# A change to a kernel

A Trainium2 kernel in raw Bass. Each change is traced through the code before it is run; then its result is given, and at the end why.

## The inputs

From the reference program:

~~~python
D_MODEL = 1024
BATCH = 1
SEQ = 2048
DEPTH = 2
DEC_BATCH = 1
DEC_SEQ = 32
PAST_LEN = 512
CHUNK = 64
EPS = 1e-6
H_A = 4
DK_A = 64
DV_A = 128
GATE_RANK_A = 16
GATE_NORM_A = 16.0
W_A = H_A * DV_A
H_B = 8
KVH_B = 2
G_B = H_B // KVH_B
HD_B = 64
W_B = H_B * HD_B
WINDOW = 128
WINDOW_CHUNKS = WINDOW // CHUNK
N_BUCKETS = 32
MAX_DISTANCE = 128
D_INNER_C = 2 * D_MODEL
P_C = 64
H_C = D_INNER_C // P_C
G_C = 4
HPG_C = H_C // G_C
N_C = 128
CONV_W = 4
CONV_DIM = D_INNER_C + 2 * G_C * N_C
N_AB = (DEPTH + 1) // 2
N_CL = DEPTH // 2
SPLIT_AB = (H_A * DK_A, H_A * DK_A, W_A, GATE_RANK_A, W_A, W_B, KVH_B * HD_B, KVH_B * HD_B, W_B)
D_IN_AB = 2 * H_A * DK_A + 2 * W_A + GATE_RANK_A + 2 * W_B + 2 * KVH_B * HD_B
SPLIT_C = (D_INNER_C, CONV_DIM, H_C)
D_IN_C = D_INNER_C + CONV_DIM + H_C
kernel_name = 'hybrid_gla_swa_ssd_stream_step'
F32 = jnp.float32
_drawn_inputs = setup_inputs
def setup_inputs(seed: int = 0) -> dict:
    key = jax.random.key(seed)
    ks = jax.random.split(key, 32)
    def nrm(i, shape, scale):
        return jax.random.normal(ks[i], shape, F32) * scale
    win_rows = min(WINDOW, PAST_LEN)
    dt0 = jnp.exp(jax.random.uniform(ks[20], (N_CL, H_C), F32) * (math.log(0.1) - math.log(0.001)) + math.log(0.001))
    dt_bias = dt0 + jnp.log(-jnp.expm1(-dt0))
    return {
        'x_prompt': nrm(0, (BATCH, SEQ, D_MODEL), 1.0),
        'x_sample': nrm(1, (DEC_BATCH, DEC_SEQ, D_MODEL), 1.0),
        'cache_swa_k': nrm(2, (N_AB, DEC_BATCH, win_rows, KVH_B, HD_B), 1.0),
        'cache_swa_v': nrm(3, (N_AB, DEC_BATCH, win_rows, KVH_B, HD_B), 1.0),
        'state_gla': nrm(4, (N_AB, DEC_BATCH, H_A, DK_A, DV_A), 0.5),
        'state_ssd': nrm(5, (N_CL, DEC_BATCH, H_C, P_C, N_C), 0.5),
        'state_conv': nrm(6, (N_CL, DEC_BATCH, CONV_W - 1, CONV_DIM), 1.0),
        'rms_g': 1.0 + nrm(7, (DEPTH, D_MODEL), 0.02),
        'w_in_ab': nrm(8, (N_AB, D_MODEL, D_IN_AB), D_MODEL ** -0.5),
        'w_gate_up_a': nrm(9, (N_AB, GATE_RANK_A, H_A * DK_A), GATE_RANK_A ** -0.5),
        'b_gate_a': nrm(10, (N_AB, H_A * DK_A), 0.1),
        'g_out_a': 1.0 + nrm(11, (N_AB, DV_A), 0.02),
        'g_q_b': 1.0 + nrm(12, (N_AB, HD_B), 0.02),
        'g_k_b': 1.0 + nrm(13, (N_AB, HD_B), 0.02),
        'sink_b': nrm(14, (N_AB, H_B), 0.5),
        'rel_bias': nrm(15, (N_BUCKETS, H_B), 0.5),
        'w_out_ab': nrm(16, (N_AB, W_A + W_B, D_MODEL), (W_A + W_B) ** -0.5),
        'w_in_c': nrm(17, (N_CL, D_MODEL, D_IN_C), D_MODEL ** -0.5),
        'conv_w_c': nrm(18, (N_CL, CONV_W, CONV_DIM), CONV_W ** -0.5),
        'conv_b_c': nrm(19, (N_CL, CONV_DIM), 0.02),
        'dt_bias_c': dt_bias,
        'a_log_c': jnp.log(jax.random.uniform(ks[21], (N_CL, H_C), F32, 1.0, 16.0)),
        'd_skip_c': 1.0 + nrm(22, (N_CL, H_C), 0.1),
        'g_y_c': 1.0 + nrm(23, (N_CL, D_INNER_C), 0.02),
        'w_out_c': nrm(24, (N_CL, D_INNER_C, D_MODEL), D_INNER_C ** -0.5),
    }
def setup_inputs(seed=0):
    import zlib
    import numpy as np
    out = dict(_drawn_inputs(seed))
    spreads = {}
    factors = {'g_out_a': 4.422, 'g_q_b': 8.0, 'g_k_b': 2.836, 'sink_b': 8.0, 'g_y_c': 4.055}
    for name, (base, spread) in spreads.items():
        noise = np.random.default_rng([zlib.crc32(name.encode()), seed]).standard_normal(out[name].shape)
        drawn = base * np.exp(spread * noise) if base else spread * noise
        out[name] = jnp.asarray(drawn.astype(out[name].dtype))
    for name, factor in factors.items():
        out[name] = (out[name] * factor).astype(out[name].dtype)
    return out
~~~

## The kernel

This version passes the check below. Parts that the changes do not touch are left out, as marked.

~~~python
from contextlib import ExitStack
import numpy as np
import concourse.bass as bass
from concourse import mybir
ALU = mybir.AluOpType
ACT = mybir.ActivationFunctionType
AX = mybir.AxisListType
F32 = mybir.dt.float32
U32 = mybir.dt.uint32
P = 128
DM = 1024
KT = DM // P
SEQ, DEC = 2048, 32
NT = 1 + SEQ // P
EPS = 1e-6
HA, DK, DV, RANK = 4, 64, 128, 16
HB, KVH, HD = 8, 2, 64
NBUCK, WIN = 32, 128
GC, HPG, PC, NC, HC = 4, 8, 64, 128, 32
DI = 2048
GW = DI // GC
CONV = DI + 2 * GC * NC
CT = CONV // P
# ... lines 24 to 40 left out
V_RMS0, V_RMS1, V_BG, V_GO, V_GQ, V_CB, V_GY = 0, 8, 16, 18, 19, 20, 44
V_ROWS = 60
def names(nc, phase, text):
    return {n: nc.alloc_semaphore(f"{phase}_{n}") for n in text.split()}
# ... lines 45 to 47 left out
class Chain:
    def __init__(self, eng, sem):
        self.eng, self.sem, self.base, self.k = eng, sem, 0, 0
    def tile(self, t):
        if not isinstance(t, int) or t > 0:
            if not hasattr(self, "per"):
                self.per = self.k
            self.base = t * self.per
        self.k = 0
# ... lines 57 to 60 left out
def prev(eng, sem, t, n=1):
    if not isinstance(t, int) or t > 0:
        eng.wait_ge(sem, n * t)
def bc(ap, n):
    a, b = ap.shape
    return ap.unsqueeze(2).to_broadcast([a, b, n])
def program(nc, a, o):
    ctx = ExitStack()
    with ctx:
        psum = [ctx.enter_context(nc.psum_tensor(f"bank{i}", [P, 512], F32)) for i in range(8)]
        def sb(name, shape, stack=ctx):
            return stack.enter_context(nc.sbuf_tensor(name, shape, F32))
        c = {}
        c["ident"] = sb("ident", [P, P])
        c["causal"] = sb("causal", [P, P])
        c["vec"] = sb("vec", [P, V_ROWS])
        c["convw"] = sb("convw", [P, TAPS * CT])
        c["convs"] = sb("convs", [P, 3 * CT])
# ... lines 79 to 81 left out
        c["dskip"] = sb("dskip", [P, HC])
# ... lines 83 to 88 left out
        d["hT"] = nc.dram_tensor("h1T", [NT, P, KT * P], F32).ap()
        d["dtok"] = nc.dram_tensor("dtok", [NT, P, 2 * HC], F32).ap()
        d["acT"] = nc.dram_tensor("acT", [NT, HC, P], F32).ap()
        d["yT"] = nc.dram_tensor("yT", [NT, P, DI // P, P], F32).ap()
# ... lines 93 to 100 left out
def setup(nc, a, c, d, w, psum):
    with ExitStack() as ctx:
        def sb(name, shape):
            return ctx.enter_context(nc.sbuf_tensor(name, shape, F32))
        rows = sb("rows", [V_ROWS, P])
# ... lines 106 to 118 left out
        def _(sp):
            r128 = "(r p) -> r p"
            for dst, src in (
# ... lines 122 to 139 left out
                (c["ident"][:, :], a["c_ident"]),
                (c["causal"][:, :], a["c_causal"]),
                (c["ones"][:, :], a["c_ones"]),
            ):
                sp.dma_start(dst, src).then_inc(s["params_in"], 16)
# ... lines 145 to 151 left out
        def _(dve):
            dve.wait_ge(s["params_in"], 16 * n_in)
            nc.vector.tensor_copy(trep[:, :, :], bc(table[:, :], P)).then_inc(s["table_spread"], 1)
            for h in range(HB):
                dve.wait_ge(s["offsets_full"], h + 1)
                nc.vector.tensor_copy(frep[:, h, :], psum[h][:, 0:REL]).then_inc(s["offsets_copied"], 1)
# ... lines 158 to 163 stand in the diff
            nc.vector.tensor_tensor(w["bias"][:, :, :], w["bias"][:, :, :],
                                    band[:, :].unsqueeze(1).to_broadcast([P, HB, 2 * P]), ALU.add).then_inc(s["set_dve"], 1)
            dve.wait_ge(s["set_dve"], 1)
            nc.vector.tensor_copy(w["bprev"][:, :, :], w["bias"][:, :, 0:P])
            dve.wait_ge(s["cols_copied"], 1)
            nc.vector.tensor_scalar(c["vec"][:, V_GQ:V_GQ + 1], c["vec"][:, V_GQ:V_GQ + 1], HD ** -0.5, None, ALU.mult)
        @block.scalar
        def _(act):
            act.wait_ge(s["params_in"], 16 * n_in)
            nc.scalar.activation(c["acol"][:, :], alog[:, :], ACT.Exp).then_inc(s["exp_a"], 1)
        @block.tensor
        def _(pe):
# ... lines 176 to 179 left out
            for k, (src, n) in enumerate(((rows, V_ROWS), (wrows, TAPS * CT), (srows, 3 * CT))):
                pe.wait_ge(s["offsets_copied"], k + 1)
                nc.tensor.transpose(psum[k][:, 0:n], src[:, :], c["ident"][0:n, 0:n]).then_inc(s["cols_full"], 1)
    return s
def layer_ab(nc, a, o, c, d, w, psum, ctx):
    def sb(name, shape):
        return ctx.enter_context(nc.sbuf_tensor(name, shape, F32))
# ... lines 187 to 193 left out
    hT = sb("hT", [P, KT, P])
# ... lines 195 to 219 left out
    st = sb("st", [P, 64])
    st2 = sb("st2", [P, 64])
    st3 = sb("st3", [P, 32])
    S = [sb("S_sample", [P, 2, DV]), sb("S_prompt", [P, 2, DV])]
# ... lines 224 to 226 left out
    dtok = sb("dtok_t", [P, 2 * HC])
    with ExitStack() as stack:
# ... lines 229 to 248 left out
        def rows(t):
            return DEC if is_sample(t) else P
        def steps(eng, start, step, end):
            start()
            step(0, True)
            with eng.Fori(1, NT - 2) as t:
                step(t, True)
            step(NT - 2, False)
            end()
# ... lines 258 to 295 left out
            def step(t, more):
                if more:
                    load_x(t + 2, xp[t + 1])
                residual(t, a["x_sample"][0] if is_sample(t) else xp[t - 1])
                stores(t)
            def end():
                step(NT - 1, False)
# ... lines 303 to 320 left out
                pool.sem_inc(s["pool_step"], 1)
                nc.gpsimd.tensor_copy(kz[:, :, :, 0:P], kz[:, :, :, P:2 * P]).then_inc(s["kv_shifted"], 1)
                pool.wait_ge(s["sc_added"], 4 * t + 4)
                pool.sem_inc(s["pool_step"], 1)
# ... lines 325 to 329 left out
                pool.sem_inc(s["pool_step"], 1)
# ... lines 331 to 335 left out
        def _(act):
# ... lines 337 to 378 left out
            def softmax(t):
# ... lines 380 to 383 left out
                for h in range(HB):
                    ins = A(sc[0:R, h, 0:nk], sc[0:R, h, 0:nk], ACT.Exp, bias=st2[0:R, 8 + h:9 + h],
                            accum_out=st2[0:R, 16 + h:17 + h])
# ... lines 387 to 400 left out
            def norm_x1(t):
                R = rows(t)
                cn.tile(t)
# ... lines 404 to 414 left out
            def time_step(t):
# ... lines 416 to 421 left out
                A(dtw[:, 1, 0:R], dtw[:, 1, 0:R], ACT.Ln, bias=1.0).then_inc(s["dt_ln"], 1)
            def q_squares(t):
                R = rows(t)
                act.wait_ge(s["qb_full"], t + 1)
                A(qn[0:R, :], B_QB[0:R, :], ACT.Square).then_inc(s["qb_sq"], 1)
            def window_in(t):
# ... lines 428 to 430 left out
                A(sqk[0:R, :], B_KV[0:R, 0:P], ACT.Square).then_inc(s["kv_sq"], 1)
# ... lines 432 to 434 left out
                A(vcur[0:R, :], B_KV[0:R, P:2 * P], ACT.Copy).then_inc(s["v_copied"], 1)
                act.wait_ge(s["qb_var"], t + 1)
                cq(A(st[0:R, 34:44], st[0:R, 24:34], ACT.Ln))
                A(st[0:R, 44:54], st[0:R, 34:44], ACT.Exp, scale=-0.5).then_inc(s["qb_ln"], 1)
                act.wait_ge(s["zb_full"], t + 1)
                A(zb[0:R, :], B_ZB[0:R, :], ACT.Exp, scale=-1.0).then_inc(s["zb_exp"], 1)
            def gla_core(t):
# ... lines 442 to 444 left out
                A(kd[0:R, :, :], B_KD[0:R, 0:2 * P].rearrange("p (j k) -> p j k", j=2), ACT.Copy).then_inc(s["kd_copied"], 1)
                act.wait_ge(s["o_full"], t + 1)
                for h in range(HA):
                    ins = A(sc[0:R, 0, 0:DV], B_O[0:R, h * DV:(h + 1) * DV], ACT.Square, accum_out=st[0:R, 8 + h:9 + h])
# ... lines 449 to 452 left out
                co(A(st[0:R, 16:20], st[0:R, 12:16], ACT.Ln))
                A(st[0:R, 20:24], st[0:R, 16:20], ACT.Exp, scale=-0.5).then_inc(s["o_ln"], 1)
                act.wait_ge(s["ktr_full"], t + 1)
                kp = B_KT[:, 0:KVH * P].rearrange("p (j r) -> p j r", j=KVH)
# ... lines 457 to 462 stand in the diff
                A(kz[HD:P, :, 1, 0:P], psum[7][HD:P, 0:KVH * P].rearrange("p (j r) -> p j r", j=KVH), ACT.Copy).then_inc(s["kcache_kept"], 1)
                norm_x(0)
                gate_low(0)
                gla_in(0)
# ... lines 467 to 470 left out
            def step(t, more):
# ... lines 472 to 482 left out
            def end():
                softmax(NT - 1)
                window_out(NT - 1)
                norm_x1(NT - 1)
                time_step(NT - 1)
            steps(act, start, step, end)
        @block.vector
        def _(dve):
            V = nc.vector
            cx, cg, cz, co, cq, ck, cb, cm, cd, cn, cdt = (Chain(dve, x) for x in (
# ... lines 493 to 563 left out
            def window_out(t):
# ... lines 565 to 577 left out
                for half in range(2):
                    dve.wait_ge(s["pv_full"], 2 * t + half + 1)
                    zh = zb[0:R, 256 * half:256 * half + 256].rearrange("p (h v) -> p h v", h=4)
# ... lines 581 to 705 left out
            def end():
                scores(NT - 1)
                turned_oa(NT - 1)
                window_out(NT - 1)
                norm_x1(NT - 1)
                turned_x1(NT - 1)
                time_step(NT - 1)
                time_step_tok(NT - 1)
            steps(dve, start, step, end)
        @block.tensor
        def _(pe):
# ... lines 717 to 811 left out
            def gate(t):
                prev(pe, s["x1_made"], t)
                project(B_ZB, 512, ZB, rows(t), s["zb_full"])
            def cores(t):
# ... lines 816 to 855 left out
                for pr in range(4):
# ... lines 857 to 861 left out
                    M(out[:, :, 0:nk], qT[:, pr, 0:R], kz[:, pr // 2, :, 0:nk], start=True, stop=True).then_inc(s["sc_full"], 1)
# ... lines 863 to 866 left out
            def start():
# ... lines 868 to 878 left out
                gate(0)
                turn_x(1)
                cores(0)
            def step(t, more):
# ... lines 883 to 888 left out
                gate(t + 1)
# ... lines 890 to 892 left out
            def end():
                window_out(NT - 1)
                layer1_in(NT - 1)
                time_step(NT - 1)
            steps(pe, start, step, end)
    return s
def layer_c(nc, a, o, c, d, psum):
    with ExitStack() as ctx:
# ... lines 901 to 912 stand in the diff
        bt = sb("b_tok", [P, P])
# ... lines 914 to 919 stand in the diff
        yT = sb("yT_t", [P, 4, P])
        ST = sb("ST", [P, GW])
        s0 = sb("s0", [P, 4, NC])
        srow = sb("srow", [P, 4, NC])
# ... lines 924 to 973 stand in the diff
            def first_state(g):
# ... lines 975 to 1013 stand in the diff
                        copy(c["tails"][:, 0, :, ct:ct + hi - lo].rearrange("p j c -> p c j"), ub[:, lo:hi, R:R + 3])
# ... lines 1015 to 1203 stand in the diff
        def sb(name, shape):
            return ctx.enter_context(nc.sbuf_tensor(name, shape, F32))
        w = sb("wout_c", [P, DI // P, DM])
        yT = [sb(f"yT_in{i}", [P, DI // P, P]) for i in range(2)]
        x1 = [sb(f"x1_in{i}", [P, DM]) for i in range(2)]
        tl = [sb(f"tail{i}", [3 * CT, P]) for i in range(2)]
# ... lines 1210 to 1216 left out
        def _(sp):
            wv = a["w_out_c"][0].rearrange("(k p) n -> p k n", p=P)
            def load(t, i, R=P):
                if not isinstance(t, int) or t > 1:
                    sp.wait_ge(sum_out[i], 8 * nth(t - 2, i))
                sp.dma_start(yT[i][:, :, 0:R], d["yT"][t][:, :, 0:R]).then_inc(y_in[i], 16)
                sp.dma_start(x1[i][0:R, :], d["x1"][t][0:R, :]).then_inc(y_in[i], 16)
            def store(t, i, dst, R=P):
                sp.wait_ge(s["sum_made"], 2 * t + 2)
                sp.dma_start(dst, x1[i][0:R, :]).then_inc(sum_out[i], 16)
# ... lines 1227 to 1245 left out
        def over_tiles(eng, tile):
            tile(0, 0, DEC)
            with eng.Fori(1, NT, 2) as t:
                tile(t, 1, P)
                tile(t + 1, 0, P)
# ... lines 1251 to 1255 left out
            def tile(t, i, R):
                dve.wait_ge(y_in[i], 16 * nth(t, i))
                for n in range(2):
                    dve.wait_ge(s["sum_full"], 2 * t + n + 1)
                    nc.vector.tensor_tensor(x1[i][0:R, 512 * n:512 * n + 512], x1[i][0:R, 512 * n:512 * n + 512],
                                            psum[2 * i + n][0:R, :], ALU.add).then_inc(s["sum_made"], 1)
# ... lines 1262 to 1267 left out
            def tile(t, i, R):
                pe.wait_ge(y_in[i], 16 * nth(t, i))
                if not isinstance(t, int) or t > 1:
                    pe.wait_ge(s["sum_made"], 2 * t - 2)
                for n in range(2):
                    for k in range(DI // P):
                        ins = nc.tensor.matmul(psum[2 * i + n][0:R, :], yT[i][:, k, 0:R], w[:, k, 512 * n:512 * n + 512],
                                               start=(k == 0), stop=(k == DI // P - 1))
                    ins.then_inc(s["sum_full"], 1)
# ... lines 1277 to 1285 left out
def constants():
    q, k = np.arange(P), np.arange(2 * P)
    n = 2 * P - 1 - np.arange(REL)
    half, exact = NBUCK // 2, NBUCK // 4
# ... lines 1290 to 1308 left out
    ins = {n: nc.dram_tensor(f"in_{n}", v.shape, F32, kind="ExternalInput").ap() for n, v in arrays.items()}
# ... lines 1310 to 1313 left out
~~~

## The check

Each version is built for the chip and then run in the instruction-level simulator with its race detector on. The run must end, and the outputs must be finite and agree with the reference within bounds. A version can fail by a data race, a semaphore race, a deadlock, NaN or inf, wrong values, a read of memory that it has not written, or a refusal by the build. The simulator fills memory that was never written with NaN and refuses most reads of bytes that still belong to an earlier tile.

## Change 1, to the kernel above

~~~diff
--- before.py
+++ after.py
@@ -158,6 +158,9 @@
             for k, (dst, n) in enumerate(((c["vec"], V_ROWS), (c["convw"], TAPS * CT), (c["convs"], 3 * CT))):
                 dve.wait_ge(s["cols_full"], k + 1)
                 nc.vector.tensor_copy(dst[:, :], psum[k][:, 0:n]).then_inc(s["cols_copied"], 1)
+            dve.wait_ge(s["cols_copied"], 3)
+            nc.vector.tensor_scalar(c["convw"][:, :], c["convw"][:, :], 0.5, None, ALU.mult)
+            nc.vector.tensor_scalar(c["vec"][:, V_CB:V_CB + CT], c["vec"][:, V_CB:V_CB + CT], 0.5, None, ALU.mult)
             dve.wait_ge(s["exp_a"], 1)
             nc.vector.tensor_scalar(c["acol"][:, :], c["acol"][:, :], -1.0, None, ALU.mult)
             dve.wait_ge(s["bias_in"], 16)
@@ -457,6 +460,7 @@
                 A(kz[0:HD, :, 0, P:P + R], kp[0:HD, :, 0:R], ACT.Copy)
                 A(kz[HD:P, :, 1, P:P + R], kp[HD:P, :, 0:R], ACT.Copy).then_inc(s["kz_made"], 1)
             def start():
+                act.preload_act_table_set("natural_log_exp_and_others")
                 act.wait_ge(s["init0"], 5)
                 act.wait_ge(s["kcache_full"], 1)
                 A(kz[0:HD, :, 0, 0:P], psum[7][0:HD, 0:KVH * P].rearrange("p (j r) -> p j r", j=KVH), ACT.Copy)
@@ -901,12 +905,12 @@
         def sb(name, shape):
             return ctx.enter_context(nc.sbuf_tensor(name, shape, F32))
         wg = [sb(f"w_group{i}", [P, KT, CG]) for i in range(2)]
-        hT = sb("hT_c", [P, KT, P])
+        hT = [sb(f"hT_c{i}", [P, KT, P]) for i in range(2)]
         acb = sb("acb", [P, HPG, P])
         dtk = sb("dtk", [P, 2 * HPG])
         ub = sb("u", [P, 6, 3 + P])
         acc = sb("conv_acc", [P, 6, P])
-        sig = sb("conv_sig", [P, 6, P])
+        th = sb("conv_tanh", [P, 6, P])
         ed = sb("ed", [P, HPG, P])
         mt = sb("mt", [P, HPG, P])
         cbm = sb("cbm", [P, P])
@@ -914,6 +918,8 @@
         xdt = sb("xdt", [P, GW])
         xw = sb("xw", [P, GW])
         xd = sb("xd", [P, GW])
+        zh = sb("z_half", [P, GW])
+        zt = sb("z_tanh", [P, GW])
         zs = sb("zs", [P, GW])
         yb = sb("yb", [P, GW])
         yn = sb("yn", [P, GW])
@@ -924,50 +930,62 @@
         eac = sb("eac", [P, HPG])
         eal = sb("eal", [P, HPG])
         st = sb("st_c", [P, 8])
-        s = names(nc, "c", """w_in0 w_in1 h_in ac_in s0_in act_chain dve_chain pool_chain pool_step tail_set
-            xbc_full u_made conv0_made conv_made sig_exp xc_made z_full z_exp
-            ed_made e_made xtr_full btr_full bt_made cb_full cbm_made m_made xdt_made xw_made eac_made
-            inter_full intra_full intra_used sup_full st_new
+        s = names(nc, "c", """w_in0 w_in1 h_in0 h_in1 ac_in s0_in act_norm dve_conv dve_y dve_w dve_norm pool_chain pool_step tail_set
+            xbc0_full xbc1_full u0_made u1_made conv0_made conv_made x_tanh xc_made z_full z_taken zs_made
+            ed_made e_made xtr_full bt_made cb_full cbm_made m_made xdt_made xd_made xw_made eac_made
+            inter_full inter_used intra_full intra_used sup_full st_new
             yb_made y_sq y_var y_ln y_rstd yn_made ytr_full yT_made y_out
             s0_full exp_full srow_made state_out""")
         block = ctx.enter_context(nc.Block())
-        def rows(t):
-            return DEC if isinstance(t, int) and t == 0 else P
-        def st_before(g, t):
-            return 19 * g + (1 if isinstance(t, int) and t == 0 else t + 2)
-        def over_tiles(eng, tile, before=None, between=None, after=None):
+        (B_X, B_BC, B_Z, B_YT, B_XT, B_CB, B_INTER, B_INTRA, B_SUP, B_STATE) = (
+            psum[0], psum[1], psum[2], psum[3], psum[4], psum[5], psum[6], (psum[7], psum[5]), psum[4], psum[3])
+        class Unit:
+            def __init__(self, g, t, odd=0):
+                self.g, self.t, self.u = g, t, NT * g + t
+                self.sample = isinstance(t, int) and t == 0
+                self.last = isinstance(t, int) and t == NT - 1
+                self.R = DEC if self.sample else P
+                self.buf = (g + (t if isinstance(t, int) else odd)) % 2
+                self.st_before = 19 * g + (1 if self.sample else t + 2)
+                self.nth2 = self.u + 2 - self.buf
+        def done(eng, sem, x, n=1):
+            if x is not None:
+                eng.wait_ge(sem, n * (x.u + 1))
+        def steps(eng, start, step, end):
+            start(Unit(0, 0))
             for g in range(GC):
-                if before:
-                    before(g)
-                tile(g, 0)
-                if between:
-                    between(g)
-                with eng.Fori(1, NT) as t:
-                    tile(g, t)
-                if after:
-                    after(g)
+                step(Unit(g, 0), Unit(g, 1), Unit(g - 1, NT - 1) if g else None)
+                step(Unit(g, 1), Unit(g, 2), Unit(g, 0))
+                with eng.Fori(2, NT - 3, 2) as t:
+                    for i in range(2):
+                        step(Unit(g, t + i, i), Unit(g, t + i + 1, i + 1), Unit(g, t + i - 1, i + 1))
+                for t in range(NT - 3, NT - 1):
+                    step(Unit(g, t), Unit(g, t + 1), Unit(g, t - 1))
+                step(Unit(g, NT - 1), Unit(g + 1, 0) if g + 1 < GC else None, Unit(g, NT - 2))
+            end(Unit(GC - 1, NT - 1))
         @block.sync
         def _(sp):
             def weights(g):
                 wv = a["w_in_c"][0].rearrange("(k p) n -> p k n", p=P)
                 if g >= 2:
                     sp.wait_ge(s["z_full"], NT * (g - 1))
+                    sp.wait_ge(s["xbc1_full"], NT * (g - 1))
                 for dst, src, n in ((0, ZC + g * GW, GW), (GW, XC + g * GW, GW), (2 * GW, BC + g * NC, NC), (2 * GW + NC, CC + g * NC, NC)):
                     sp.dma_start(wg[g % 2][:, :, dst:dst + n], wv[:, :, src:src + n]).then_inc(
                         (s["w_in0"], s["w_in1"])[g % 2], 16)
-            def load(g, t):
-                R, u = rows(t), NT * g + t
-                prev(sp, s["z_full"], u)
-                sp.dma_start(hT[:, :, 0:R], d["hT"][t].rearrange("p (k r) -> p k r", k=KT)[:, :, 0:R]).then_inc(s["h_in"], 16)
-                prev(sp, s["ed_made"], u)
-                prev(sp, s["eac_made"], u)
-                prev(sp, s["xdt_made"], u)
-                sp.dma_start(acb[:, :, 0:R], d["acT"][t][g * HPG:(g + 1) * HPG, 0:R].partition_broadcast(P)).then_inc(s["ac_in"], 16)
-                sp.dma_start(dtk[0:R, :], d["dtok"][t][0:R, 2 * HPG * g:2 * HPG * (g + 1)]).then_inc(s["ac_in"], 16)
-            def store(g, t):
-                R, u = rows(t), NT * g + t
-                sp.wait_ge(s["yT_made"], u + 1)
-                sp.dma_start(d["yT"][t][:, 4 * g:4 * g + 4, 0:R], yT[:, :, 0:R]).then_inc(s["y_out"], 16)
+            def load_h(x, before):
+                done(sp, s["xbc1_full"], before)
+                sp.dma_start(hT[x.buf][:, :, 0:x.R], d["hT"][x.t].rearrange("p (k r) -> p k r", k=KT)[:, :, 0:x.R]).then_inc(
+                    (s["h_in0"], s["h_in1"])[x.buf], 16)
+            def load_ac(x, before):
+                done(sp, s["ed_made"], before)
+                done(sp, s["eac_made"], before)
+                done(sp, s["xdt_made"], before)
+                sp.dma_start(acb[:, :, 0:x.R], d["acT"][x.t][x.g * HPG:(x.g + 1) * HPG, 0:x.R].partition_broadcast(P)).then_inc(s["ac_in"], 16)
+                sp.dma_start(dtk[0:x.R, :], d["dtok"][x.t][0:x.R, 2 * HPG * x.g:2 * HPG * (x.g + 1)]).then_inc(s["ac_in"], 16)
+            def store(x):
+                done(sp, s["yT_made"], x)
+                sp.dma_start(d["yT"][x.t][:, 4 * x.g:4 * x.g + 4, 0:x.R], yT[:, :, 0:x.R]).then_inc(s["y_out"], 16)
             def state(g, k, dst):
                 sp.wait_ge(s["srow_made"], 2 * g + k + 1)
                 sp.dma_start(dst[0, 0, g * HPG:(g + 1) * HPG].rearrange("(q h) p n -> (h p) q n", h=2), srow[:, :, :]).then_inc(s["state_out"], 16)
@@ -975,39 +993,40 @@
                 if g:
                     sp.wait_ge(s["s0_full"], g)
                 sp.dma_start(s0[:, :, :], a["state_ssd"][0, 0, g * HPG:(g + 1) * HPG].rearrange("(q h) p n -> (h p) q n", h=2)).then_inc(s["s0_in"], 16)
-            first_state(0)
-            load(0, 0)
-            weights(0)
-            weights(1)
-            for g in range(GC):
-                load(g, 1)
-                store(g, 0)
-                state(g, 0, o["ssd_sample"])
-                with sp.Fori(1, NT - 1) as t:
-                    load(g, t + 1)
-                    store(g, t)
-                if g + 1 < GC:
-                    first_state(g + 1)
-                    load(g + 1, 0)
-                store(g, NT - 1)
-                state(g, 1, o["ssd_prompt"])
-                if g + 2 < GC:
-                    weights(g + 2)
+            def start(first):
+                first_state(0)
+                load_h(first, None)
+                load_ac(first, None)
+                weights(0)
+                load_h(Unit(0, 1), None)
+                weights(1)
+            def step(cur, nxt, prv):
+                if nxt is not None and not nxt.last:
+                    load_h(Unit(nxt.g, nxt.t + 1, 1 - nxt.buf + nxt.g), cur)
+                elif nxt is not None and nxt.g + 1 < GC:
+                    load_h(Unit(nxt.g + 1, 0), cur)
+                if prv is not None:
+                    store(prv)
+                if nxt is not None:
+                    load_ac(nxt, cur)
+                if cur.sample:
+                    state(cur.g, 0, o["ssd_sample"])
+                    if cur.g + 1 < GC:
+                        first_state(cur.g + 1)
+                if cur.last:
+                    state(cur.g, 1, o["ssd_prompt"])
+                    if cur.g + 2 < GC:
+                        weights(cur.g + 2)
+            steps(sp, start, step, store)
             sp.wait_ge(s["y_out"], 16 * GC * NT)
             sp.wait_ge(s["state_out"], 32 * GC)
         @block.gpsimd
         def _(pool):
-            link = Chain(pool, s["pool_chain"])
             copy = nc.gpsimd.tensor_copy
             parts = lambda g: ((0, 4, 4 * g), (4, 5, 16 + g), (5, 6, 20 + g))
-            def before(g):
-                for lo, hi, ct in parts(g):
-                    src = c["convs"][:, :].rearrange("p (j c) -> p c j", j=3)[:, ct:ct + hi - lo, :]
-                    ins = copy(ub[:, lo:hi, 0:3], src)
-                ins.then_inc(s["tail_set"], 1)
             def tile(g, t):
-                R, u = rows(t), NT * g + t
-                pool.wait_ge(s["conv_made"], u + 1)
+                R = DEC if isinstance(t, int) else P
+                pool.wait_ge(s["conv_made"], NT * g + t + 1)
                 pool.sem_inc(s["pool_step"], 1)
                 if isinstance(t, int):
                     for lo, hi, ct in parts(g):
@@ -1015,189 +1034,280 @@
                     nc.gpsimd.memset(ub[:, :, 0:3], 0.0).then_inc(s["tail_set"], 1)
                 else:
                     copy(ub[:, :, 0:3], ub[:, :, R:R + 3]).then_inc(s["tail_set"], 1)
-            def after(g):
+            for g in range(GC):
+                for lo, hi, ct in parts(g):
+                    src = c["convs"][:, :].rearrange("p (j c) -> p c j", j=3)[:, ct:ct + hi - lo, :]
+                    ins = copy(ub[:, lo:hi, 0:3], src)
+                ins.then_inc(s["tail_set"], 1)
+                tile(g, 0)
+                with pool.Fori(1, NT) as t:
+                    tile(g, t)
                 pool.wait_ge(s["tail_set"], 18 * (g + 1))
                 for lo, hi, ct in parts(g):
                     ins = copy(c["tails"][:, 1, :, ct:ct + hi - lo].rearrange("p j c -> p c j"), ub[:, lo:hi, 0:3])
                 ins.then_inc(s["pool_chain"], 1)
                 pool.wait_ge(s["pool_chain"], g + 1)
-            over_tiles(pool, tile, before, None, after)
         @block.scalar
         def _(act):
-            link = Chain(act, s["act_chain"])
+            link = Chain(act, s["act_norm"])
             A = nc.scalar.activation
-            def tile(g, t):
-                R, u = rows(t), NT * g + t
-                link.tile(u)
-                act.wait_ge(s["ac_in"], 32 * u + 32)
-                prev(act, s["yb_made"], u)
-                A(eac[0:R, :], dtk[0:R, HPG:2 * HPG], ACT.Exp)
-                A(eal[:, :], acb[:, :, R - 1], ACT.Exp).then_inc(s["eac_made"], 1)
-                act.wait_ge(s["tail_set"], 18 * g + t + 1)
-                act.wait_ge(s["xbc_full"], 2 * u + 1)
-                A(ub[:, 0:4, 3:3 + R], psum[0][:, :].rearrange("p (j r) -> p j r", j=4)[:, :, 0:R], ACT.Copy)
-                act.wait_ge(s["xbc_full"], 2 * u + 2)
-                A(ub[:, 4:6, 3:3 + R], psum[1][:, 0:2 * P].rearrange("p (j r) -> p j r", j=2)[:, :, 0:R], ACT.Copy).then_inc(s["u_made"], 1)
-                act.wait_ge(s["u_made"], u + 1)
-                prev(act, s["sup_full"], u)
+            def gate(x, before):
+                done(act, s["z_full"], x)
+                done(act, s["zs_made"], before)
+                A(zt[0:x.R, :], B_Z[0:x.R, :], ACT.Tanh, scale=0.5)
+                A(zh[0:x.R, :], B_Z[0:x.R, :], ACT.Copy, scale=0.5).then_inc(s["z_taken"], 1)
+            def channels(x):
+                R = x.R
+                act.wait_ge(s["tail_set"], 18 * x.g + x.t + 1)
+                done(act, s["xbc0_full"], x)
+                A(ub[:, 0:4, 3:3 + R], B_X[:, :].rearrange("p (j r) -> p j r", j=4)[:, :, 0:R], ACT.Copy).then_inc(s["u0_made"], 1)
+                done(act, s["xbc1_full"], x)
+                A(ub[:, 4:6, 3:3 + R], B_BC[:, 0:2 * P].rearrange("p (j r) -> p j r", j=2)[:, :, 0:R], ACT.Copy).then_inc(s["u1_made"], 1)
+            def norm_sum(x):
+                done(act, s["yb_made"], x)
+                A(yn[0:x.R, :], yb[0:x.R, :], ACT.Square, accum_out=st[0:x.R, 0:1]).then_inc(s["y_sq"], 1)
+            def norm(x):
+                R = x.R
+                link.tile(x.u)
+                done(act, s["y_var"], x)
+                link(A(st[0:R, 2:3], st[0:R, 1:2], ACT.Ln))
+                A(st[0:R, 3:4], st[0:R, 2:3], ACT.Exp, scale=-0.5).then_inc(s["y_ln"], 1)
+                done(act, s["y_rstd"], x)
+                A(yn[0:R, :], yb[0:R, :], ACT.Copy, scale=st[0:R, 5:6]).then_inc(s["yn_made"], 1)
+            def start(first):
+                gate(first, None)
+                channels(first)
+            def step(cur, nxt, prv):
+                R, g = cur.R, cur.g
+                done(act, s["u0_made"], cur)
+                done(act, s["u1_made"], cur)
+                done(act, s["inter_full"], prv)
                 for i in range(6):
                     ct = (4 * g + i, 16 + g, 20 + g)[max(0, i - 3)]
                     ins = A(acc[:, i, 0:R], ub[:, i, 3:3 + R], ACT.Identity, scale=c["convw"][:, 3 * CT + ct:3 * CT + ct + 1],
                             bias=c["vec"][:, V_CB + ct:V_CB + ct + 1])
                 ins.then_inc(s["conv0_made"], 1)
-                act.wait_ge(s["ed_made"], u + 1)
-                prev(act, s["intra_full"], u)
+                act.wait_ge(s["st_new"], cur.st_before)
+                done(act, s["ac_in"], cur, 32)
+                A(eac[0:R, :], dtk[0:R, HPG:2 * HPG], ACT.Exp)
+                A(eal[:, :], acb[:, :, R - 1], ACT.Exp).then_inc(s["eac_made"], 1)
+                done(act, s["ed_made"], cur)
                 A(ed[0:R, :, 0:R], ed[0:R, :, 0:R], ACT.Exp).then_inc(s["e_made"], 1)
-                act.wait_ge(s["conv_made"], u + 1)
-                A(sig[:, :, 0:R], acc[:, :, 0:R], ACT.Exp, scale=-1.0).then_inc(s["sig_exp"], 1)
-                act.wait_ge(s["z_full"], u + 1)
-                A(zs[0:R, :], psum[2][0:R, :], ACT.Exp, scale=-1.0).then_inc(s["z_exp"], 1)
-                act.wait_ge(s["btr_full"], u + 1)
-                A(bt[0:R, :], psum[4][0:R, 0:P], ACT.Copy).then_inc(s["bt_made"], 1)
-                act.wait_ge(s["yb_made"], u + 1)
-                A(yn[0:R, :], yb[0:R, :], ACT.Square, accum_out=st[0:R, 0:1]).then_inc(s["y_sq"], 1)
-                act.wait_ge(s["y_var"], u + 1)
-                link(A(st[0:R, 2:3], st[0:R, 1:2], ACT.Ln))
-                A(st[0:R, 3:4], st[0:R, 2:3], ACT.Exp, scale=-0.5).then_inc(s["y_ln"], 1)
-                act.wait_ge(s["y_rstd"], u + 1)
-                A(yn[0:R, :], yb[0:R, :], ACT.Copy, scale=st[0:R, 5:6]).then_inc(s["yn_made"], 1)
-            over_tiles(act, tile)
+                if prv is not None:
+                    norm_sum(prv)
+                done(act, s["conv_made"], cur)
+                A(th[:, :, 0:R], acc[:, :, 0:R], ACT.Tanh).then_inc(s["x_tanh"], 1)
+                if prv is not None:
+                    norm(prv)
+                if nxt is not None:
+                    gate(nxt, cur)
+                    channels(nxt)
+            def end(last):
+                norm_sum(last)
+                norm(last)
+            steps(act, start, step, end)
         @block.vector
         def _(dve):
-            link = Chain(dve, s["dve_chain"])
+            cv, cy, cw, cn = Chain(dve, s["dve_conv"]), Chain(dve, s["dve_y"]), Chain(dve, s["dve_w"]), Chain(dve, s["dve_norm"])
             V = nc.vector
             heads = lambda ap: ap.rearrange("p (h e) -> p h e", h=HPG)
-            def before(g):
+            def first_state(g):
                 dve.wait_ge(s["s0_full"], g + 1)
-                V.tensor_copy(ST[:, :], psum[3][:, :]).then_inc(s["st_new"], 1)
+                V.tensor_copy(ST[:, :], B_STATE[:, :]).then_inc(s["st_new"], 1)
             def export(g, k):
                 dve.wait_ge(s["exp_full"], 2 * g + k + 1)
                 if g or k:
                     dve.wait_ge(s["state_out"], 16 * (2 * g + k))
-                V.tensor_copy(srow[:, :, :], psum[3][:, :].rearrange("p (q n) -> p q n", q=4)).then_inc(s["srow_made"], 1)
-            def between(g):
-                export(g, 0)
-                V.memset(ST[:, :], 0.0).then_inc(s["st_new"], 1)
-            def tile(g, t):
-                R, u = rows(t), NT * g + t
-                link.tile(u)
-                dve.wait_ge(s["ac_in"], 32 * u + 32)
+                V.tensor_copy(srow[:, :, :], B_STATE[:, :].rearrange("p (q n) -> p q n", q=4)).then_inc(s["srow_made"], 1)
+            def decays(x):
+                R = x.R
+                done(dve, s["ac_in"], x, 32)
                 for h in range(HPG):
                     ins = V.tensor_scalar(ed[0:R, h, 0:R], acb[0:R, h, 0:R], dtk[0:R, HPG + h:HPG + h + 1], 0.0,
                                           ALU.subtract, ALU.min)
                 ins.then_inc(s["ed_made"], 1)
-                dve.wait_ge(s["conv0_made"], u + 1)
+            def conv(x):
+                R, g = x.R, x.g
+                cv.tile(x.u)
+                done(dve, s["conv0_made"], x)
                 for tap in (2, 1, 0):
                     for i in range(6):
                         ct = (4 * g + i, 16 + g, 20 + g)[max(0, i - 3)]
                         ins = V.scalar_tensor_tensor(acc[:, i, 0:R], ub[:, i, tap:tap + R], c["convw"][:, tap * CT + ct:tap * CT + ct + 1],
                                                      acc[:, i, 0:R], ALU.mult, ALU.add)
                     if tap:
-                        link(ins)
+                        cv(ins)
                 ins.then_inc(s["conv_made"], 1)
-                dve.wait_ge(s["sig_exp"], u + 1)
-                link(V.tensor_scalar(sig[:, :, 0:R], sig[:, :, 0:R], 1.0, None, ALU.add))
-                link(V.reciprocal(sig[:, :, 0:R], sig[:, :, 0:R]))
-                V.tensor_tensor(acc[:, :, 0:R], acc[:, :, 0:R], sig[:, :, 0:R], ALU.mult).then_inc(s["xc_made"], 1)
-                dve.wait_ge(s["z_exp"], u + 1)
-                link(V.tensor_scalar(zs[0:R, :], zs[0:R, :], 1.0, None, ALU.add))
-                link(V.reciprocal(zs[0:R, :], zs[0:R, :]))
-                V.tensor_tensor(zs[0:R, :], psum[2][0:R, :], zs[0:R, :], ALU.mult)
-                dve.wait_ge(s["xtr_full"], u + 1)
-                V.tensor_tensor(heads(xdt[0:R, :]), heads(psum[3][0:R, :]), bc(dtk[0:R, 0:HPG], PC), ALU.mult).then_inc(s["xdt_made"], 1)
-                V.tensor_tensor(heads(xd[0:R, :]), heads(psum[3][0:R, :]), bc(c["dskip"][0:R, g * HPG:(g + 1) * HPG], PC), ALU.mult)
-                dve.wait_ge(s["e_made"], u + 1)
-                dve.wait_ge(s["xdt_made"], u + 1)
-                V.tensor_tensor(heads(xw[0:R, :]), heads(xdt[0:R, :]), bc(ed[0:R, :, R - 1], PC), ALU.mult).then_inc(s["xw_made"], 1)
-                dve.wait_ge(s["cb_full"], u + 1)
-                V.tensor_tensor(cbm[0:R, 0:R], psum[5][0:R, 0:R], c["causal"][0:R, 0:R], ALU.mult).then_inc(s["cbm_made"], 1)
-                dve.wait_ge(s["cbm_made"], u + 1)
-                V.tensor_tensor(mt[0:R, :, 0:R], ed[0:R, :, 0:R], cbm[0:R, 0:R].unsqueeze(1).to_broadcast([R, HPG, R]),
-                                ALU.mult).then_inc(s["m_made"], 1)
-                dve.wait_ge(s["eac_made"], u + 1)
-                dve.wait_ge(s["inter_full"], u + 1)
-                link(V.tensor_tensor(heads(yb[0:R, :]), heads(psum[6][0:R, :]), bc(eac[0:R, :], PC), ALU.mult))
-                link(V.tensor_tensor(yb[0:R, :], yb[0:R, :], xd[0:R, :], ALU.add))
-                dve.wait_ge(s["st_new"], st_before(g, t))
-                link(V.tensor_tensor(heads(ST[:, :]), heads(ST[:, :]), bc(eal[:, :], PC), ALU.mult))
-                dve.wait_ge(s["sup_full"], u + 1)
-                V.tensor_tensor(ST[:, :], ST[:, :], psum[1][:, :], ALU.add).then_inc(s["st_new"], 1)
+            def heads_sum(x):
+                R = x.R
+                cy.tile(x.u)
                 for half in range(2):
-                    dve.wait_ge(s["intra_full"], 2 * u + half + 1)
+                    dve.wait_ge(s["intra_full"], 2 * x.u + half + 1)
                     yv = yb[0:R, 256 * half:256 * half + 256].rearrange("p (q e c) -> p q e c", q=2, e=2)
-                    iv = psum[(7, 0)[half]][0:R, :].rearrange("p (q f e c) -> p q f e c", q=2, f=2, e=2)
+                    iv = B_INTRA[half][0:R, :].rearrange("p (q f e c) -> p q f e c", q=2, f=2, e=2)
                     for e in range(2):
                         ins = V.tensor_tensor(yv[:, :, e, :], yv[:, :, e, :], iv[:, :, e, e, :], ALU.add)
                 ins.then_inc(s["intra_used"], 1)
-                dve.wait_ge(s["intra_used"], u + 1)
+                done(dve, s["intra_used"], x)
                 V.tensor_tensor(yb[0:R, :], yb[0:R, :], zs[0:R, :], ALU.mult).then_inc(s["yb_made"], 1)
-                dve.wait_ge(s["y_sq"], u + 1)
-                V.tensor_scalar(st[0:R, 1:2], st[0:R, 0:1], 1.0 / GW, EPS, ALU.mult, ALU.add).then_inc(s["y_var"], 1)
-                dve.wait_ge(s["y_ln"], u + 1)
-                link(V.scalar_tensor_tensor(st[0:R, 4:5], st[0:R, 3:4], -0.5, st[0:R, 3:4], ALU.mult, ALU.mult))
-                link(V.tensor_tensor(st[0:R, 4:5], st[0:R, 4:5], st[0:R, 1:2], ALU.mult))
+            def norm(x):
+                R = x.R
+                cn.tile(x.u)
+                done(dve, s["y_ln"], x)
+                cn(V.scalar_tensor_tensor(st[0:R, 4:5], st[0:R, 3:4], -0.5, st[0:R, 3:4], ALU.mult, ALU.mult))
+                cn(V.tensor_tensor(st[0:R, 4:5], st[0:R, 4:5], st[0:R, 1:2], ALU.mult))
                 V.scalar_tensor_tensor(st[0:R, 5:6], st[0:R, 4:5], 1.5, st[0:R, 3:4], ALU.add, ALU.mult).then_inc(s["y_rstd"], 1)
-                dve.wait_ge(s["ytr_full"], u + 1)
-                prev(dve, s["y_out"], u, 16)
-                V.tensor_tensor(yT[:, :, 0:R], psum[3][:, :].rearrange("p (k r) -> p k r", k=4)[:, :, 0:R],
+            def variance(x):
+                done(dve, s["y_sq"], x)
+                V.tensor_scalar(st[0:x.R, 1:2], st[0:x.R, 0:1], 1.0 / GW, EPS, ALU.mult, ALU.add).then_inc(s["y_var"], 1)
+            def turned(x, before):
+                R, g = x.R, x.g
+                done(dve, s["ytr_full"], x)
+                done(dve, s["y_out"], before, 16)
+                V.tensor_tensor(yT[:, :, 0:R], B_YT[:, :].rearrange("p (k r) -> p k r", k=4)[:, :, 0:R],
                                 bc(c["vec"][:, V_GY + 4 * g:V_GY + 4 * g + 4], R), ALU.mult).then_inc(s["yT_made"], 1)
-            over_tiles(dve, tile, before, between, lambda g: export(g, 1))
+            def scan(x, before):
+                R, g = x.R, x.g
+                cw.tile(x.u)
+                done(dve, s["xtr_full"], x)
+                V.tensor_tensor(heads(xdt[0:R, :]), heads(B_XT[0:R, :]), bc(dtk[0:R, 0:HPG], PC), ALU.mult).then_inc(s["xdt_made"], 1)
+                done(dve, s["cb_full"], x)
+                V.tensor_copy(bt[0:R, :], B_CB[0:R, 0:P]).then_inc(s["bt_made"], 1)
+                V.tensor_tensor(cbm[0:R, 0:R], B_CB[0:R, P:P + R], c["causal"][0:R, 0:R], ALU.mult).then_inc(s["cbm_made"], 1)
+                done(dve, s["e_made"], x)
+                done(dve, s["cbm_made"], x)
+                V.tensor_tensor(mt[0:R, :, 0:R], ed[0:R, :, 0:R], cbm[0:R, 0:R].unsqueeze(1).to_broadcast([R, HPG, R]),
+                                ALU.mult).then_inc(s["m_made"], 1)
+                done(dve, s["xdt_made"], x)
+                V.tensor_tensor(heads(xw[0:R, :]), heads(xdt[0:R, :]), bc(ed[0:R, :, R - 1], PC), ALU.mult).then_inc(s["xw_made"], 1)
+                V.tensor_tensor(heads(xd[0:R, :]), heads(B_XT[0:R, :]), bc(c["dskip"][0:R, g * HPG:(g + 1) * HPG], PC), ALU.mult).then_inc(s["xd_made"], 1)
+                done(dve, s["inter_full"], x)
+                done(dve, s["eac_made"], x)
+                done(dve, s["yn_made"], before)
+                V.tensor_tensor(heads(yb[0:R, :]), heads(B_INTER[0:R, :]), bc(eac[0:R, :], PC), ALU.mult).then_inc(s["inter_used"], 1)
+                dve.wait_ge(s["st_new"], x.st_before)
+                cw(V.tensor_tensor(heads(ST[:, :]), heads(ST[:, :]), bc(eal[:, :], PC), ALU.mult))
+                done(dve, s["inter_used"], x)
+                done(dve, s["xd_made"], x)
+                cw(V.tensor_tensor(yb[0:R, :], yb[0:R, :], xd[0:R, :], ALU.add))
+                done(dve, s["sup_full"], x)
+                V.tensor_tensor(ST[:, :], ST[:, :], B_SUP[:, :], ALU.add).then_inc(s["st_new"], 1)
+            def start(first):
+                first_state(0)
+            def step(cur, nxt, prv):
+                R = cur.R
+                decays(cur)
+                conv(cur)
+                if prv is not None:
+                    heads_sum(prv)
+                done(dve, s["z_taken"], cur)
+                V.scalar_tensor_tensor(zs[0:R, :], zt[0:R, :], 1.0, zh[0:R, :], ALU.add, ALU.mult).then_inc(s["zs_made"], 1)
+                if prv is not None:
+                    variance(prv)
+                done(dve, s["x_tanh"], cur)
+                V.scalar_tensor_tensor(acc[:, :, 0:R], th[:, :, 0:R], 1.0, acc[:, :, 0:R], ALU.add, ALU.mult).then_inc(s["xc_made"], 1)
+                if prv is not None:
+                    norm(prv)
+                    turned(prv, two_before(prv))
+                scan(cur, prv)
+                if cur.sample:
+                    export(cur.g, 0)
+                    V.memset(ST[:, :], 0.0).then_inc(s["st_new"], 1)
+                if cur.last:
+                    export(cur.g, 1)
+                    if nxt is not None:
+                        first_state(nxt.g)
+            def two_before(x):
+                if isinstance(x.t, int) and x.u == 0:
+                    return None
+                return Unit(x.g - 1, NT - 1) if x.sample else Unit(x.g, x.t - 1)
+            def end(last):
+                heads_sum(last)
+                variance(last)
+                norm(last)
+                turned(last, two_before(last))
+            steps(dve, start, step, end)
         @block.tensor
         def _(pe):
             M, T = nc.tensor.matmul, nc.tensor.transpose
-            def before(g):
+            def first_state(g):
                 pe.wait_ge(s["s0_in"], 16 * g + 16)
                 if g:
                     pe.wait_ge(s["srow_made"], 2 * g)
                 for q in range(4):
-                    ins = T(psum[3][:, q * P:(q + 1) * P], s0[:, q, :], c["ident"][:, :])
+                    ins = T(B_STATE[:, q * P:(q + 1) * P], s0[:, q, :], c["ident"][:, :])
                 ins.then_inc(s["s0_full"], 1)
-            def export(g, k):
-                pe.wait_ge(s["st_new"], 19 * g + (2 if k == 0 else 19))
-                pe.wait_ge(s["yT_made"], NT * g + (1 if k == 0 else NT))
+            def export(x, before, k):
+                pe.wait_ge(s["st_new"], x.st_before + 1)
+                done(pe, s["yT_made"], before)
                 for q in range(4):
-                    ins = T(psum[3][:, q * P:(q + 1) * P], ST[:, q * P:(q + 1) * P], c["ident"][:, :])
+                    ins = T(B_STATE[:, q * P:(q + 1) * P], ST[:, q * P:(q + 1) * P], c["ident"][:, :])
                 ins.then_inc(s["exp_full"], 1)
-            def tile(g, t):
-                R, u = rows(t), NT * g + t
-                w = wg[g % 2]
-                if isinstance(t, int):
-                    pe.wait_ge((s["w_in0"], s["w_in1"])[g % 2], 64 * (g // 2 + 1))
-                pe.wait_ge(s["h_in"], 16 * u + 16)
-                prev(pe, s["intra_used"], u)
-                for j in range(6):
+            def gate(x, before):
+                if x.sample:
+                    pe.wait_ge((s["w_in0"], s["w_in1"])[x.g % 2], 64 * (x.g // 2 + 1))
+                pe.wait_ge((s["h_in0"], s["h_in1"])[x.buf], 8 * x.nth2)
+                done(pe, s["z_taken"], before)
+                for k in range(KT):
+                    ins = M(B_Z[0:x.R, :], hT[x.buf][:, k, 0:x.R], wg[x.g % 2][:, k, 0:GW], start=(k == 0), stop=(k == KT - 1))
+                ins.then_inc(s["z_full"], 1)
+            def channels(x, before, part):
+                done(pe, (s["u0_made"], s["u1_made"])[part], before)
+                for j in (range(4), range(4, 6))[part]:
+                    out = (B_X, B_BC)[part][:, (j % 4) * P:(j % 4) * P + x.R]
                     for k in range(KT):
-                        ins = M(psum[j // 4][:, (j % 4) * P:(j % 4) * P + R], w[:, k, GW + j * P:GW + (j + 1) * P], hT[:, k, 0:R],
+                        ins = M(out, wg[x.g % 2][:, k, GW + j * P:GW + (j + 1) * P], hT[x.buf][:, k, 0:x.R],
                                 start=(k == 0), stop=(k == KT - 1))
-                    if j in (3, 5):
-                        ins.then_inc(s["xbc_full"], 1)
-                for k in range(KT):
-                    ins = M(psum[2][0:R, :], hT[:, k, 0:R], w[:, k, 0:GW], start=(k == 0), stop=(k == KT - 1))
-                ins.then_inc(s["z_full"], 1)
-                pe.wait_ge(s["xc_made"], u + 1)
-                pe.wait_ge(s["st_new"], st_before(g, t))
-                prev(pe, s["yT_made"], u)
+                ins.then_inc((s["xbc0_full"], s["xbc1_full"])[part], 1)
+            def turned(x):
+                R = x.R
+                done(pe, s["yn_made"], x)
+                for k in range(4):
+                    ins = T(B_YT[:, k * P:k * P + R], yn[0:R, k * P:(k + 1) * P], c["ident"][0:R, 0:R])
+                ins.then_inc(s["ytr_full"], 1)
+            def start(first):
+                first_state(0)
+                gate(first, None)
+                channels(first, None, 0)
+                channels(first, None, 1)
+            def step(cur, nxt, prv):
+                R = cur.R
+                if nxt is not None:
+                    gate(nxt, cur)
+                    channels(nxt, cur, 0)
+                pe.wait_ge(s["st_new"], cur.st_before)
+                if prv is not None:
+                    turned(prv)
+                done(pe, s["xc_made"], cur)
                 for j in range(4):
-                    ins = T(psum[3][0:R, j * P:(j + 1) * P], acc[:, j, 0:R], c["ident"][:, :])
+                    ins = T(B_XT[0:R, j * P:(j + 1) * P], acc[:, j, 0:R], c["ident"][:, :])
                 ins.then_inc(s["xtr_full"], 1)
-                T(psum[4][0:R, 0:P], acc[:, 4, 0:R], c["ident"][:, :]).then_inc(s["btr_full"], 1)
-                M(psum[5][0:R, 0:R], acc[:, 4, 0:R], acc[:, 5, 0:R], start=True, stop=True).then_inc(s["cb_full"], 1)
-                M(psum[6][0:R, :], acc[:, 5, 0:R], ST[:, :], start=True, stop=True).then_inc(s["inter_full"], 1)
-                pe.wait_ge(s["bt_made"], u + 1)
-                pe.wait_ge(s["xw_made"], u + 1)
-                pe.wait_ge(s["u_made"], u + 1)
-                M(psum[1][:, :], bt[0:R, :], xw[0:R, :], start=True, stop=True).then_inc(s["sup_full"], 1)
-                pe.wait_ge(s["m_made"], u + 1)
+                done(pe, s["intra_used"], prv)
+                T(B_CB[0:R, 0:P], acc[:, 4, 0:R], c["ident"][:, :])
+                M(B_CB[0:R, P:P + R], acc[:, 4, 0:R], acc[:, 5, 0:R], start=True, stop=True).then_inc(s["cb_full"], 1)
+                done(pe, s["inter_used"], prv)
+                M(B_INTER[0:R, :], acc[:, 5, 0:R], ST[:, :], start=True, stop=True).then_inc(s["inter_full"], 1)
+                if nxt is not None:
+                    channels(nxt, cur, 1)
+                done(pe, s["m_made"], cur)
                 for h in range(HPG):
-                    ins = M(psum[(7, 0)[h // 4]][0:R, (h % 4) * P:(h % 4 + 1) * P], mt[0:R, h, 0:R],
+                    ins = M(B_INTRA[h // 4][0:R, (h % 4) * P:(h % 4 + 1) * P], mt[0:R, h, 0:R],
                             xdt[0:R, (h // 2) * P:(h // 2 + 1) * P], start=True, stop=True)
                     if h % 4 == 3:
                         ins.then_inc(s["intra_full"], 1)
-                pe.wait_ge(s["yn_made"], u + 1)
-                for k in range(4):
-                    ins = T(psum[3][:, k * P:k * P + R], yn[0:R, k * P:(k + 1) * P], c["ident"][0:R, 0:R])
-                ins.then_inc(s["ytr_full"], 1)
-            over_tiles(pe, tile, before, lambda g: export(g, 0), lambda g: export(g, 1))
+                done(pe, s["xw_made"], cur)
+                done(pe, s["xd_made"], cur)
+                M(B_SUP[:, :], bt[0:R, :], xw[0:R, :], start=True, stop=True).then_inc(s["sup_full"], 1)
+                if cur.sample:
+                    export(cur, prv, 0)
+                if cur.last:
+                    export(cur, prv, 1)
+                    if nxt is not None:
+                        first_state(nxt.g)
+            def end(last):
+                pe.wait_ge(s["srow_made"], 2 * GC)
+                turned(last)
+            steps(pe, start, step, end)
     return s
 def project_c(nc, a, o, c, d, psum):
     with ExitStack() as ctx:
~~~

### Trace

1. Hunks in order.
 - Setup: vector halves `c["convw"]` and `vec[:, V_CB:V_CB+CT]` after `cols_copied` 3.
 - Layer ab: scalar gains `preload_act_table_set`.
 - Layer c buffers: `hT` becomes two, `sig` becomes `th`, and `zh`, `zt` are new.
 - Semaphores are renamed and split, banks renamed, and `Unit`, `done`, `steps` replace `over_tiles`.
 - Sync: `load_h`, `load_ac`, `store`, `state` are re-ordered. Pool: same work inline.
 - Scalar, vector and tensor are software-pipelined over cur, nxt, prv. Bank 4 holds XT and SUP, bank 5 holds B^T, CB and INTRA half 1, bank 3 holds YT and STATE.

2. Arithmetic. With weights and bias halved, `acc` = v/2; `(th + 1) * acc` = v/2·(1+tanh(v/2)) = silu(v). The gate uses `zt` = tanh(z/2) and `zh` = z/2, giving silu(z). Is the column range right? V_CB = 20 and CT = 24 give 20..43, and V_GY starts at 44. The later V_GQ scaling touches column 19 only. The halving reads copies that `dve.wait_ge(s["cols_copied"], 3)` has completed. The raw conv state (`convs`, `ub`, `tails`) is not scaled. Values hold.

3. Table preload. The Trainium skill's ScalarE page names `natural_log_exp_and_others` as holding exp and ln. It also says a back-end pass loads a table before every activation that needs one, so Tanh in layer c gets its own load. The builder's handling of the call is not shown.

4. Trip counts. NT = 17. `Fori(2, 14, 2)` gives t = 2..12, with i = 0,1 covering 2..13; then 14, 15, then 16. All 17 units run once per group. Buffer: u = 17g+t has parity g+t. In the loop t is even, so `odd` = i gives that parity; prv and nxt use i+1. For `load_h`, odd = 1 - nxt.buf + g gives buf = 1 - nxt.buf. The `h_in` wait is 8·nth2: u=0 gives 16, u=1 gives 16, u=2 gives 32, u=67 gives 8·68 = 544 = 34 loads. All match.

5. `hT` reuse. Start loads units 0 and 1; step cur loads cur+2 after `done(sp, s["xbc1_full"], before)` with before = cur. The last reader is channels part 1, and matmuls complete in order. At cur = (g,15) it loads (g+1,0); at (g,16), (g+1,1). In the last group both are skipped. One load per semaphore is in flight. Weights g+2 wait for 17(g+1) of both `z_full` and `xbc1_full`, which covers group g.

6. `acb` and `dtk`. Reload waits for `ed_made`, `eac_made` and `xdt_made` of cur, and these are all their readers. `ac_in` reaches 32(u+1) before the next pair is issued, so no shared-count ambiguity arises.

7. `st_new` counts per group: first state 1, unit 0 makes 2, memset 3, unit t makes t+3, unit 16 makes 19. `st_before` is 1 for t=0 and t+2 otherwise: t=1 needs 3, t=8 needs 10, t=16 needs 18. Export waits st_before+1: 2 and 19. Correct.

8. Bank 3. Does turned(prv) overwrite a YT still being read? Tensor waits `st_new` at cur.st_before, posted by scan(prv), which follows turned(prv-1) on the vector FIFO. Export waits `yT_made` of prv. The next user after the sample export needs count 3, posted by the memset after the srow copy. `first_state` waits `srow_made` 2g, and the final turned waits `srow_made` 8. Closed.

9. Bank 4. XT(cur) waits the same `st_new`, so SUP(prv) has been read. SUP(cur) waits `xw_made` and `xd_made`, and xd is the last XT reader. Bank 5: CB(cur) waits `intra_used` of prv; INTRA half 1 waits `m_made`, behind the `bt` copy and `cbm`. Bank 6 waits `inter_used`, bank 7 `intra_used`, bank 2 `z_taken`, banks 0 and 1 `u0_made`, `u1_made`. Start flags clear bits only, not data, and B^T and CB are single complete writes at disjoint columns.

10. `bt_made` has no waiter. Can SUP read `bt` early? `bt` is copied before `cbm`, `mt`, `xw` and `xd` on vector; the Trainium skill's PSUM page calls that queue strict FIFO, and mt also waited `cbm_made`. `xw_made` therefore covers it.

11. SBUF reuse.
 - `acc`: scalar rewrites after `inter_full` of prv, the last of XT, B^T, CB, INTER.
 - `th`: the same wait covers it, since tensor had waited `xc_made` of prv.
 - `yn`: norm_sum(prv) follows that wait too; turned(prv-1) precedes INTER(prv) on tensor. In `end`, `yb_made` of the last unit follows its `intra_full`, later than turned(15).
 - `yb`: scan waits `yn_made` of before.
 - `mt`, `xdt`: heads_sum(prv) waited both `intra_full` values. `xw`, `bt`: `sup_full` of prv was waited in scan(prv).
 - `eac`, `eal`: the `st_new` wait covers both readers.
 - `ub`: channels(nxt) waits `tail_set` 18g+t+1, posted after `conv_made` of cur.
 - `yT`: turned(prv) waits `y_out` for prv-1; two_before gives None at u=0 and (g-1,16) after a sample.

12. `zs`. heads_sum(prv) reads it into `yb`, then after `z_taken` the next value is written with no wait on `yb_made`. Is that a race? Both are vector instructions, reader first, on one FIFO at the same partitions. It is a write after a read, whereas the read-after-write hazard is the one the Trainium skill warns of. The write streams behind the read. `zt` and `zh` are rewritten only after `zs_made`. Read-after-write chains in the new code carry waits: cv, cw, cn, `intra_used`, `inter_used`, `xd_made`.

13. Chains. `per` is set at u=1 from u=0: 2 for cv, cw, cn, 1 for scalar's link. `cy` makes no calls, so its 0 is harmless.

14. Cycle search, middle step. Scalar makes conv0; vector conv, then heads_sum(prv), zs, variance after `y_sq`; scalar tanh; vector xc, norm; scalar `yn`; tensor turned(prv), XT, CB, INTER, channels part 1 of nxt, whose `u1_made` of cur came a step earlier. Gate(nxt) on tensor needs `z_taken` of cur and the `hT` load of nxt, also earlier. Vector scan then gets `xtr_full`, `cb_full`, `inter_full`, and `sup_full` after its own `xw_made`. Sync at (g,0) stalls on `srow_made`, but h for (g,1) and ac for (g,1) were issued before. Export at (g,0) needs the state store of g-1, already issued. No cycle.

15. Space: growth is 4 KiB for `hT` plus 4 KiB for `zh` and `zt`; layer c is near 134 KiB plus small constants, far below 208 KiB. New operands are fp32; scalar and vector read PSUM, pool does not.

16. Weighing: no fault is found. The riskiest access is the bank 5 reuse for B^T, CB and INTRA half 1, closed by `done(pe, s["intra_used"], prv)` and `done(pe, s["m_made"], cur)`. What remains is the unwaited same-engine rewrite of `zs` and the preload call. The forecast is a pass.

Verdict before the run: it passes the check (chance of passing: 87 in 100).

### Result

The version failed with a data race.

~~~text
RaceCondition: Single-core race (core 0)
WRITE(zs) without proper synchronization with prior op READ(zs) which is DVE instruction #1399, but this WRITE is only synchronized with DVE instructions through #1398.
Prior Instruction I-4191 : DVE TensorTensor wait:S[c_intra_used]>=1 out=[dt.float32@yb_set:[[512, 32], [1, 512]]] in=[dt.float32@yb_set:[[512, 32], [1, 512]], dt.float32@zs_set:[[512, 32], [1, 512]]] op=AluOpType.mult  update:S[c_yb_made]++1
Current Instruction I-4193 : DVE TensorScalarPtr wait:S[c_z_taken]>=2 out=[dt.float32@zs_set:[[512, 128], [1, 512]]] in=[dt.float32@z_tanh_set:[[512, 128], [1, 512]], 1, dt.float32@z_half_set:[[512, 128], [1, 512]]] op0=AluOpType.add reverse0=False op1=AluOpType.mult reverse1=False apply_transpose=False is_tensor_scalar_addr=False is_scalar_tensor_tensor=True is_tensor_tensor_scan=False negate_second_output=False  update:S[c_zs_made]++1
~~~

## Trying a fix

Step 12 names this rewrite but calls it safe. I-4191 (#1399), the read in `heads_sum(prv)`, posts `c_yb_made`; I-4193 writes `zs` after `c_z_taken`>=2, ordered only through #1398. The new `zs` line in the vector `step` must wait for `yb_made` of `prv`; no twin stands in print.

~~~diff
--- before.py
+++ after.py
@@ -1202,4 +1202,5 @@
                     heads_sum(prv)
                 done(dve, s["z_taken"], cur)
+                done(dve, s["yb_made"], prv)
                 V.scalar_tensor_tensor(zs[0:R, :], zt[0:R, :], 1.0, zh[0:R, :], ALU.add, ALU.mult).then_inc(s["zs_made"], 1)
                 if prv is not None:
~~~

The added wait counts `prv.u + 1`, which the earlier multiply in `heads_sum(prv)` posts on the same engine, so it orders the `zs` read before the rewrite and cannot close a cycle. `done` skips `None` at the first unit. No space is added. The remaining risk is a later race hidden by this one; the other rewrites of `ed`, `xd`, `yb`, `st` and the PSUM banks trace as ordered by waits. Chance of passing: 88 in 100.

The patched version passed the check.

The run confirms that the one added wait removes the race, and no later fault showed; the patched version was not run on a chip. It cures the fault: the rewrite now follows the reader's completion. It gives up any overlap of the `zs` write with the preceding multiply. Moving that write below `variance(prv)` would serve too, since its `y_sq` wait follows scalar's wait for `yb_made`.

## Why change 1 failed

The message gives the rule: the checker wants a known completion even between two conflicting accesses by vector instructions. Before the change, scalar ran `prev(act, s["yb_made"], u)` before writing `zs`, and vector then waited for `z_exp`.

Chip harm is unclear: the Trainium skill's VectorE page has an op wait for the pipe to empty, an unheld one excepted; its measured stale cases are reads after writes. A chip run: not run.

The trace in hindsight. Step 12 went wrong. It closed its suspicion with "reader first, on one FIFO" and "The write streams behind the read". That takes queue order as completion order, and takes the absence of a warning about writes after reads as permission. "At the same partitions" was also loose: the read covers 32 partitions and the write 128, both from the same start.

The printed code showed the need: the new `gate` waits for `z_full` and `zs_made`, but not for the `yb_made` of the unit whose `zs` is about to be replaced. Listing the waits removed with the old `zs` write would have exposed the lost edge.

Step 16 carried the pair as a leftover doubt and ranked the bank 5 reuse above it. Its count of no faults falls with step 12. The trip counts, semaphore values and bank reuse in steps 4 to 9 recount correctly, and the patched version passed with all of them unchanged.

To carry over. When a pipelining change moves the producer of a buffer to the engine that also reads it, check that the overwrite has a semaphore path from the last reader's completion. Under this checker, order on the vector queue does not replace that path, even for a write after a read.
